# A change to a kernel

A Trainium2 kernel in raw Bass. Each change is traced through the code before it is run; then its result is given, and at the end why.

## The inputs

From the reference program:

~~~python
D_MODEL = 1024
BATCH = 1
SEQ = 512
DEPTH = 2
N_EVEN = (DEPTH + 1) // 2
N_ODD = DEPTH // 2
D_FF = 2816
RMS_EPS = 1e-6
ROPE_THETA = 10000.0
GLA_HEADS = 4
GLA_DK = 64
GLA_DV = 128
GLA_GATE_RANK = 16
GLA_GATE_TAU = 16.0
GLA_CHUNK = 64
POOL_WINDOWS = (2, 4, 8, 16)
POOL_GROUPS = 4
POOL_GROUP_DIM = 128
POOL_DIM = POOL_GROUPS * POOL_GROUP_DIM
ATT_HEADS = 8
ATT_KV_HEADS = 2
ATT_HEAD_DIM = 128
IDX_HEADS = 4
IDX_DIM = 64
TOPK_MAX = 256
Q_BLOCK = 128
EVEN_SIZES = (GLA_HEADS * GLA_DK, GLA_HEADS * GLA_DK, GLA_HEADS * GLA_DV, GLA_HEADS * GLA_DV, GLA_GATE_RANK, POOL_DIM)
EVEN_IN = sum(EVEN_SIZES)
EVEN_SPLITS = tuple(int(s) for s in np.cumsum(EVEN_SIZES)[:-1])
EVEN_MIX = GLA_HEADS * GLA_DV + POOL_DIM
ODD_SIZES = (ATT_HEADS * ATT_HEAD_DIM, ATT_KV_HEADS * ATT_HEAD_DIM, ATT_KV_HEADS * ATT_HEAD_DIM, IDX_HEADS * IDX_DIM, IDX_DIM, IDX_HEADS)
ODD_IN = sum(ODD_SIZES)
ODD_SPLITS = tuple(int(s) for s in np.cumsum(ODD_SIZES)[:-1])
CHUNK = 64
def setup_inputs(seed=0):
    out = dict(first_inputs(seed))
    for name, value in second_inputs(seed + 1).items():
        if name != "x":
            out[name + "_2"] = value
    return out
def setup_inputs(seed=0):
    import zlib
    import numpy as np
    out = dict(_drawn_inputs(seed))
    spreads = {}
    factors = {'ffn1_norm': 3.213,
     'ffn2_norm': 4.175,
     'gla_out_norm': 14.901,
     'pool_scale': 10.645,
     'final_norm': 2.782,
     'ada_b_2': 3.18,
     'a_norm_w_2': 3.113,
     'b_qn_w_2': 8.0,
     'b_kn_w_2': 8.0}
    for name, (base, spread) in spreads.items():
        noise = np.random.default_rng([zlib.crc32(name.encode()), seed]).standard_normal(out[name].shape)
        drawn = base * np.exp(spread * noise) if base else spread * noise
        out[name] = __import__('jax').numpy.asarray(drawn.astype(out[name].dtype))
    for name, factor in factors.items():
        out[name] = (out[name] * factor).astype(out[name].dtype)
    return out
~~~

## The kernel

This version passes the check below. Parts that the changes do not touch are left out, as marked.

~~~python
from contextlib import ExitStack
import concourse.bass as bass
from concourse import mybir
ALU = mybir.AluOpType
ACT = mybir.ActivationFunctionType
AX = mybir.AxisListType
F32 = mybir.dt.float32
F32R = mybir.dt.float32r
I32 = mybir.dt.int32
P = 128
T = 512
D = 1024
KT = D // P
TT = T // P
# ... lines 15 to 24 left out
GLA_CH = T // GLA_CHUNK
# ... lines 26 to 28 left out
GDN_QK, GDN_HEADS, GDN_DH, CONV = 8, 16, 128, 4
GDN_QW, GDN_VW = GDN_QK * GDN_DH, GDN_HEADS * GDN_DH
GDN_Z, GDN_B = 2 * GDN_QW + GDN_VW, 2 * GDN_QW + 2 * GDN_VW
FOX_HEADS, FOX_DH = 16, 64
INV_BLOCK = 16
INV_PART = 64
RAW, SPLIT, BANKS = 4, 4, 4
# ... lines 36 to 55 left out
        first = BASE[f"ffn{f}"][0] + AHEAD
        n += max(0, min(b - first, 4 * ADA_TURNS))
    return n
def raw_of(b):
    return b + ada_loads_before(b)
# ... lines 61 to 63 left out
class Steps:
    def __init__(self, sem, names, lead=0):
        self.sem, self.names, self.n, self.lead = sem, list(names), len(names), lead
        self.at = {name: k + 1 + lead for k, name in enumerate(self.names)}
        assert len(self.at) == self.n
        self.next = 0
    def done(self, name):
        assert self.names[self.next % self.n] == name, (name, self.names[self.next % self.n])
        self.next += 1
        return self.sem, 1
    def after(self, name, turn=0):
        return self.sem, turn * self.n + self.at[name]
    def turns_before(self, turn):
        return self.sem, turn * self.n + self.lead
def col(i, n=1, step=T):
    return bass.ds(i * step, n * step)
def first_and_second_block(nc, a, out):
    with ExitStack() as ctx:
        def sem(name):
            return ctx.enter_context(nc.semaphore(name))
        cursor = [16512]
        def sb(name, cols, dt=F32, parts=P):
            at = cursor[0]
            cursor[0] += -(-cols * 4 // 32) * 32
            return nc.alloc_sbuf_tensor_at(name, [parts, cols], dt, offset=at)
        hres = sb("hres", KT * T)
        x_hi, x_lo = sb("x_hi", KT * T, F32R), sb("x_lo", KT * T, F32R)
        w_raw = [sb(f"w_raw{s}", D) for s in range(RAW)]
        w_hi = [sb(f"w_hi{s}", D, F32R) for s in range(SPLIT)]
        w_lo = [sb(f"w_lo{s}", D, F32R) for s in range(SPLIT)]
        sumsq, rstd = sb("sumsq", T), sb("rstd", T)
        arena = cursor[0]
        cursor[0] += 48 * T * 4
        def tile(name, k, n=1, dt=F32):
            assert k + n <= 48
            return nc.alloc_sbuf_tensor_at(name, [P, n * T], dt, offset=arena + k * T * 4)
        h_hi, h_lo = tile("h_hi", 0, FT, F32R), tile("h_lo", FT, FT, F32R)
        gate_s = [tile(f"gate_s{s}", 44 + s) for s in range(2)]
        prod = [tile(f"prod{s}", 46 + s) for s in range(2)]
        xn = [tile(f"xn{s}", 46 + s) for s in range(2)]
        sq = [tile(f"sq{k}", 46 + k) for k in range(2)]
        diag = [tile(f"diag{k}", 44 + k) for k in range(2)]
        sq_w = [tile(f"sq_w{k}", 44 + k) for k in range(2)]
        sumsq_w = rstd
        ada_lo = sumsq
        ident_r, ones_r, causal_r = sb("ident_r", P, F32R), sb("ones_r", P, F32R), sb("causal_r", P, F32R)
        fox_pick = sb("fox_pick", FOX_HEADS)
        eye16, own_block = sb("eye16", INV_BLOCK), sb("own_block", INV_PART // INV_BLOCK)
        ident, ones, ones64 = sb("ident", P), sb("ones", P), sb("ones64", P)
# ... lines 113 to 117 left out
        gate_w = sb("gate_w", 256, parts=16)
# ... lines 119 to 124 left out
        eps_c, half_pi, nfox_b, dt_b, neg_a, eps2_c, eps_q = (small[:, k:k + 1] for k in range(7))
        std4, rs4 = (small[:, 56 + 8 * k:64 + 8 * k] for k in range(2))
# ... lines 127 to 134 left out
        bank = [ctx.enter_context(nc.psum_tensor(f"bank{k}", [P, T], F32)) for k in range(8)]
        w_loaded = [sem(f"w_loaded{s}") for s in range(RAW)]
        part_loaded = sem("part_loaded")
        w_hi_done = sem("w_hi_done")
        w_lo_done = sem("w_lo_done")
        block_done = sem("block_done")
# ... lines 141 to 145 left out
        eps_made, cond_made = sem("eps_made"), sem("cond_made")
        squared, sum_added = sem("squared"), sem("sum_added")
        squared_w, sum_added_w, sw_made, sw_squared = sem("squared_w"), sem("sum_added_w"), sem("sw_made"), sem("sw_squared")
# ... lines 149 to 154 stand in the diff
        ada_made, ada_added, ada_summed = sem("ada_made"), sem("ada_added"), sem("ada_summed")
        normed = sem("normed")
        mod_done = sem("mod_done")
# ... lines 158 to 160 left out
        block = ctx.enter_context(nc.Block())
        pe_, act_, dve_, pool_, sp_ = nc.tensor, nc.scalar, nc.vector, nc.gpsimd, nc.sync
        def load_raw(sp, raw, src, i=0, n=0, cols=(0, P), kts=KT):
            sp.wait_ge(w_lo_done, raw + 1 + i * n)
            dst = w_raw[raw % RAW].rearrange("p (k c) -> p k c", c=P)[:, 0:kts, cols[0]:cols[1]]
            sp.dma_start(dst, src).then_inc(w_loaded[raw % RAW], 16)
        def load(sp, b, src, i=0, n=0, cols=(0, P), kts=KT):
            load_raw(sp, raw_of(b), src, i, n, cols, kts)
        def load_parts(sp, b, before, parts):
            raw = raw_of(b)
            sp.wait_ge(w_lo_done, raw + 1)
            for k, (src, (c0, c1)) in enumerate(parts):
# ... lines 173 to 176 left out
                else:
                    sp.dma_start(dst, src).then_inc(w_loaded[raw % RAW], 16)
        def loaded(raw, i=0, n=0):
            return w_loaded[raw % RAW], 16 * (raw // RAW + 1) + i * (16 * n // RAW)
        def split_hi(act, b, i=0, n=0, raws=None):
            raw = raw_of(b)
            act.wait_ge(*loaded(raw, i, n if raws is None else raws))
            act.wait_ge(block_done, b + 1 + i * n)
            act.activation(w_hi[b % SPLIT][:], w_raw[raw % RAW][:], ACT.Copy).then_inc(w_hi_done, 1)
        def split_lo(dve, b, i=0, n=0):
# ... lines 187 to 193 stand in the diff
            for kk, kt in enumerate(kts):
                if part is not None and kk // (KT // parts) != part:
# ... lines 196 to 201 stand in the diff
                mm.then_inc(block_done, 1)
        def x_of(buf):
            return lambda kt: buf[:, kt * T:kt * T + T]
        def weight_cols(w, i, k0=0, k1=KT):
            return w.rearrange("(k p) n -> p k n", p=P)[:, k0:k1, i]
        def in_turns(eng, count, body):
            turns = count // 4
            if turns > 1:
                with eng.Fori(0, turns) as i:
# ... lines 211 to 220 left out
        def project_pe(pe, run, b0, t0, count, r=None, begun=0):
# ... lines 222 to 230 left out
            for u in range(begun, min(count, 4)):
                if u == begun and r is not None:
                    one(u, 0, 0, 0)
                    spread_pe(pe, r)
# ... lines 235 to 237 left out
            if count > 4:
                with pe.Fori(1, count // 4) as i:
                    for u in range(4):
                        one(u, i, 4)
                for u in range(count // 4 * 4, count):
# ... lines 243 to 253 stand in the diff
                dve.wait_ge(block_done, SPLIT + b0 + u + 1 + i * n)
                take(u + i * n, bank[(t0 + u) % BANKS][:]).then_inc(tile_free, 1)
            in_turns(dve, count, one)
        def cuts(kts):
            return [range(k, min(k + KT, kts)) for k in range(0, kts, KT)]
        def down_sp(sp, w, b0, kts):
            parts = cuts(kts)
            with sp.Fori(0, KT // 4) as i:
                for q in range(4):
                    for m, ks in enumerate(parts):
                        load(sp, b0 + q * len(parts) + m, weight_cols(w, bass.ds(i * (4 * P) + q * P, P), ks[0], ks[-1] + 1),
                             i, 4 * len(parts), kts=len(ks))
# ... lines 266 to 273 left out
        def down_pe(pe, b0, t0, kts, hi, lo, h_sem, h_count):
            parts = cuts(kts)
            with pe.Fori(0, KT // 4) as i:
                for q in range(4):
                    pe.wait_ge(tile_free, t0 + q + 1 + i * 4)
                    for m, ks in enumerate(parts):
                        if q == 0:
                            pe.wait_ge(h_sem, h_count - (kts - 1 - ks[-1]))
                        products(pe, b0 + q * len(parts) + m, bank[(t0 + q) % BANKS][:], x_of(hi), x_of(lo), ks,
                                 m == 0, m == len(parts) - 1, i, 4 * len(parts))
        def down_dve(dve, b0, t0, kts, scale, after=None):
            n = len(cuts(kts))
            for q in range(KT):
# ... lines 287 to 290 left out
                dve.wait_ge(block_done, SPLIT + b0 + q * n + n)
                r = hres[:, q * T:q * T + T]
                s = scale if isinstance(scale, float) else scale[:, q:q + 1]
                dve.scalar_tensor_tensor(r, bank[(t0 + q) % BANKS][:], s, r, ALU.mult, ALU.add).then_inc(tile_free, 1)
# ... lines 295 to 301 stand in the diff
                    act.wait_ge(sw_made, 1)
                if r:
# ... lines 304 to 310 stand in the diff
            act.activation((sq[k % 2] if k else sumsq)[:], x, ACT.Square).then_inc(squared, 1)
            if r == W_NORM:
                act.activation((sq_w[k % 2] if k else sumsq_w)[:], x, ACT.Square, scale=sw[:, k:k + 1]).then_inc(squared_w, 1)
# ... lines 314 to 323 stand in the diff
                    if k > 1:
# ... lines 325 to 380 stand in the diff
            act.activation(x_hi[:, x], hres[:, x], ACT.Copy, scale=gain[:, k:k + 1]).then_inc(x_hi_done, 1)
        def fold_act(act, gain, r, ready, count0):
            def after(k):
                fold_hi(act, gain, k, ready, count0)
                square_act(act, r, k, ready, count0)
            return after
        def fold_dve(dve, gain, run, ready, count0):
            def after(k):
                dve.wait_ge(ready, count0 + k)
                dve.wait_ge(x_hi_done, KT * run + k + 1)
                x = slice(k * T, k * T + T)
                dve.scalar_tensor_tensor(x_lo[:, x], hres[:, x], gain[:, k:k + 1], x_hi[:, x].bitcast(F32),
                                         ALU.mult, ALU.subtract).then_inc(x_ready, 1)
            return after
        def weights_act(act):
            act.wait_ge(sw_squared, 1)
            act.activation(sw[:], sw[:], ACT.Sqrt, bias=eps_c).then_inc(sw_made, 1)
        def folded_act(act, r):
            std_act(act, r)
            act.wait_ge(rstd_in_bank, r + 1)
            act.activation(rstd[:], bank[4][:], ACT.Copy).then_inc(rstd_done, 1)
        def folded_dve(dve, r):
# ... lines 403 to 414 stand in the diff
                hi = x_hi[:, k * T:k * T + T].bitcast(F32)
                dve.scalar_tensor_tensor(x_lo[:, k * T:k * T + T], xn[k % 2][:], shift[:, k:k + 1], hi,
                                         ALU.add, ALU.subtract).then_inc(x_ready, 1)
            for k in range(KT):
                if k >= 2:
                    low(k - 2)
                    dve.wait_ge(x_ready, KT * run + k - 1)
                dve.scalar_tensor_tensor(xn[k % 2][:], hres[:, k * T:k * T + T], gain[:, k:k + 1], bank[4][:],
                                         ALU.mult, ALU.mult).then_inc(xn_done, 1)
            low(KT - 2)
            low(KT - 1)
        def final_norm_dve(dve):
            dve.wait_ge(final_in_bank, 1)
            for k in range(KT):
                x = hres[:, k * T:k * T + T]
                dve.scalar_tensor_tensor(x, x, par[:, R_FINAL + k:R_FINAL + k + 1], bank[7][:], ALU.mult, ALU.mult).then_inc(normed, 1)
# ... lines 431 to 500 left out
        def ffn_pe(pe, f, run, r, begun=0):
# ... lines 502 to 546 left out
        def ffn_dve(dve, f, r, after, first=None):
# ... lines 548 to 581 left out
        class Gla:
# ... lines 583 to 595 left out
            e_mid, e_end, e_all, end = ([gla_cols[:, (2 * k + m) * GLA_CH:(2 * k + m + 1) * GLA_CH] for m in range(2)] for k in range(4))
# ... lines 597 to 631 left out
        def gla_pe(pe, run, r):
# ... lines 633 to 733 left out
            def part(q, kts, first, last):
# ... lines 735 to 756 left out
        def gla_act(act, r, after):
# ... lines 758 to 828 left out
            def high(h):
                act.wait_ge(*G.dve.after(f"og{h}" if h < 4 else f"pw{h - 4}"))
                act.activation(h_hi[:, h * T:h * T + T], G.out(h)[:], ACT.Copy).then_inc(*s.done(f"hi{h}"))
# ... lines 832 to 837 left out
        def gla_dve(dve, r, after):
            G, s = Gla, Gla.dve
            def taken(n):
                u = GLA_BLOCKS.index(n)
                split_lo(dve, G.b0 + u + AHEAD)
                dve.wait_ge(block_done, SPLIT + G.b0 + u + 1)
                out = G.a_lr if n == "a" else {"q": G.q, "k": G.k, "v": G.v, "g": G.g, "u": G.u}[n[0]][int(n[1])]
                dve.tensor_tensor(out[:], gla_bank(n)[:], rstd[:], ALU.mult).then_inc(tile_free, 1)
# ... lines 846 to 893 left out
            def normed(h):
                dve.wait_ge(*G.act.after(f"rs{h}"))
                dve.tensor_tensor(G.o_n[h][:], G.o_n[h][:], G.o_rs[h][:], ALU.mult).then_inc(*s.done(f"on{h}"))
# ... lines 897 to 922 left out
            def low(h):
                dve.wait_ge(*G.act.after(f"hi{h}"))
                x = slice(h * T, h * T + T)
                dve.tensor_tensor(h_lo[:, x], G.out(h)[:], h_hi[:, x].bitcast(F32), ALU.subtract).then_inc(*s.done(f"lo{h}"))
# ... lines 927 to 970 left out
        class Dsa:
# ... lines 972 to 975 left out
            bias = [tile(f"dsa_bias{t}", 16 + t, dt=F32R) for t in range(TT)]
# ... lines 977 to 979 left out
            part = [tile(f"dsa_part{m}", (47, 46)[m]) for m in range(2)]
# ... lines 981 to 1130 left out
        def dsa_act(act, r, after):
# ... lines 1132 to 1177 left out
            def high(n):
                t, _, g, _ = dsa_unit(n * DSA_GROUP)
                act.wait_ge(*H.pe.after(f"pv{n * DSA_GROUP + DSA_GROUP - 1}"))
                act.activation(by_heads(h_hi, t, g), heads3(dsa_out(n)), ACT.Copy).then_inc(*H.act.done(f"hi{n}"))
# ... lines 1182 to 1195 left out
        def dsa_dve(dve, r, after):
# ... lines 1197 to 1210 left out
            def taken(u, dst):
                split_lo(dve, S.b0 + u + AHEAD)
                dve.wait_ge(block_done, SPLIT + S.b0 + u + 1)
                dve.tensor_tensor(dst[:], bank[(S.t0 + u) % BANKS][:], rstd[:], ALU.mult).then_inc(tile_free, 1)
# ... lines 1215 to 1284 left out
            def low(n):
                t, _, g, _ = dsa_unit(n * DSA_GROUP)
                dve.wait_ge(*H.act.after(f"hi{n}"))
                dve.tensor_tensor(by_heads(h_lo, t, g), heads3(dsa_out(n)), by_heads(h_hi, t, g).bitcast(F32), ALU.subtract).then_inc(*H.dve.done(f"lo{n}"))
# ... lines 1289 to 1327 left out
        class Gdn:
            b0, t0 = BASE["gdn"]
            o_hi, o_lo = ([tile(f"gdn_o_{n}{h}", k + h, dt=F32R) for h in range(2)] for n, k in (("hi", 0), ("lo", 2)))
            gb, dec, eg_row = ([tile(f"gdn_{n}{h}", k + h) for h in range(2)] for n, k in (("gb", 4), ("dec", 6), ("eg_row", 8)))
            sq, dn_off = ([tile(f"gdn_{n}{h}", k + h) for h in range(2)] for n, k in (("sq", 10), ("dn_off", 12)))
# ... lines 1333 to 1337 left out
            zs = [tile(f"gdn_zs{h}", 18 + h) for h in range(2)]
            v_tok, kdec, qdec, attnT, E, Pw, W1, W2, W3, W5 = (
# ... lines 1340 to 1347 left out
            rows_saved, gb_loaded, out_done, halves_begun = (sem(f"gdn_{n}") for n in ("rows_saved", "gb_loaded", "out_done", "halves_begun"))
            prep_pe = Steps(sem("gdn_prep_pe"), ["turn", "last"])
            prep_act = Steps(sem("gdn_prep_act"), ["beta", "x", "ax", "ex", "ln", "ea", "eg", "egl", "kd"])
            prep_dve = Steps(sem("gdn_prep_dve"), ["sp", "g", "cum", "last_row", "beta", "gt", "diff", "neg_eg", "negb", "pick"])
            prep_pool = Steps(sem("gdn_prep_pool"), ["gates", "ones", "reset", "zero"])
        class GdnAt:
            def __init__(self, kind, m=0):
                self.kind, self.m = kind, m
                names = {"front": "q k v0 v1", "first": "q k v0 v1 z0 z1", "mid": "q k v0 v1 Oa Ob z0 z1", "last": "z0 z1 Oa Ob", "end": "Oa Ob"}[kind].split()
                self.b = Gdn.b0 + {"front": 1, "first": 5, "mid": 11 + 8 * m, "last": 59, "end": 63}[kind]
                self.t = Gdn.t0 + {"front": 1, "first": 5, "mid": 11 + 14 * m, "last": 95, "end": 105}[kind]
                self.block = {n: self.b + k for k, n in enumerate(names)}
                outs = [x for n in names for x in ([f"O{q}" for q in range(KT)] if n == "Oa" else [] if n == "Ob" else [n])]
                self.tile = {n: self.t + k for k, n in enumerate(outs)}
            def bank(self, n):
                return bank[self.tile[n] % BANKS]
            def free(self, n, i):
                return tile_free, self.tile[n] + 1 + i * 28
            def taken(self, n, i):
                return tile_free, BANKS + self.tile[n] + 1 + i * 28
            def through(self, n, i):
                return block_done, SPLIT + self.block[n] + 1 + i * 16
# ... lines 1370 to 1377 left out
        GDN_SPLITS = {"first": {"start": "q", "vc": "k", "f": "v0", "f2": "v1", "at": "z0", "end": "z1"},
                      "mid": {"start": "q", "vc": "k", "f": "v0", "f2": "v1", "at": "Oa", "vn3": "Ob", "end": "z0 z1"},
                      "last": {"start": "z0", "f": "z1", "f2": "Oa", "vn3": "Ob"}}
        GDN_STEPS = INV_BLOCK - 1
        GDN_EARLY = ("q", "k", "v0")
        class GdnNext:
            pe = Steps(sem("gdn_next_pe"), ["sum_q", "sum_k"])
            act = Steps(sem("gdn_next_act"), ["cw0", "cw1", "cs0", "cw2", "cs1", "sq_q", "sq_k", "cw3", "ss_q", "ss_k", "cs2", "cs3",
                                              "ln_q", "ln_k", "rs_q", "rs_k", "eg_0", "eg_1", "dec_0", "dec_1"])
            dve = Steps(sem("gdn_next_dve"), [f"c{n}{u}" for u in range(4) for n in "ab"])
            pool = Steps(sem("gdn_next_pool"), both(["da", "db"]) + ["n_k", "n_q"] + both(["dn", "in", "off"]))
# ... lines 1389 to 1394 stand in the diff
                       + [n for t in range(TT) for n in (both([f"ks{t}"]) if t else []) + both([f"vn{t}"])
                          + [f"{n}{t}_{h}" for h in range(2) for n in (["o", "ds"] if t < TT - 1 else ["o"])]]
                       + both(["sum"]))
            act = Steps(sem("gdn_act"), ["kc", "vc_0", "vc_1", "fa", "fb", "c", "f2a", "y", "bt", "ct"]
                        + [n for t in range(TT) for n in both([f"vn{t}"])] + both(["sq", "oc"]))
            dve = Steps(sem("gdn_dve"), both(["m", "in", "E", "at"]) + [f"{n}{k}" for k in range(GDN_STEPS) for n in ("ta", "tb")]
                        + ["P", "PT", "ga", "gb", "ha", "hb", "f2b", "va", "vb", "at"]
                        + [n for t in range(TT) for n in (both([f"r{t}"]) if t else []) + (both([f"s{t}"]) if t < TT - 1 else [])])
            pool = Steps(sem("gdn_pool"), both(["qd"]) + ["eye"] + both(["kd"]))
        def gdn_turns(eng, body):
            body(0, None, 0, GdnAt("first"))
# ... lines 1406 to 1414 left out
        def first(h):
            return bank[(4, 7)[h]]
# ... lines 1417 to 1465 left out
        def gdn_pe(pe, run):
# ... lines 1467 to 1492 left out
            def out_tile(at, i, p, q):
                pe.wait_ge(*at.free(f"O{q}", i))
                if q == 0:
                    pe.wait_ge(*GdnOut.dve.after("lo_1", p))
                out = at.bank(f"O{q}")
                for h, n in enumerate(("Oa", "Ob")):
                    b = at.block[n]
                    if q == 0:
                        pe.wait_ge(w_lo_done, RAW + raw_of(b) + 1 + i * 16)
                    x, s = slice(q * P, q * P + P), b % SPLIT
                    pe.matmul(out[:], w_hi[s][:, x], G.o_hi[h][:], start=h == 0, stop=False)
                    pe.matmul(out[:], w_hi[s][:, x], G.o_lo[h][:], start=False, stop=False)
                    mm = pe.matmul(out[:], w_lo[s][:, x], G.o_hi[h][:], start=False, stop=h == 1)
                    if q == KT - 1:
                        mm.then_inc(block_done, 1)
                if q < KT - 1:
                    mm.then_inc(G.out_done, 1)
# ... lines 1510 to 1532 left out
            def turn(j, p, i, at):
# ... lines 1534 to 1620 left out
                            pe.matmul(first(h)[:, 2 * P:3 * P], G.kdec[h][:, x], new, start=True, stop=True).then_inc(*H.pe.done(f"ds{t}_{h}"))
                    beside(f"ds{t}" if t < TT - 1 else f"o{t}")
                for h in range(2):
# ... lines 1624 to 1631 stand in the diff
        def gdn_conv(u, odd):
            return (Gdn.qT, Gdn.kT[odd], Gdn.vT[0], Gdn.vT[1])[u]
        GDN_CONV = ("q", "k", "v0", "v1")
        def gdn_act(act, after):
            G, N, H, s = Gdn, GdnNext, GdnTurn, Gdn.prep_act
            project_act(act, G.b0, 1)
            act.wait_ge(tile_free, BANKS + G.t0 + 1)
# ... lines 1639 to 1641 left out
            act.activation(G.x[r, :], G.raw[r, :], ACT.Identity, bias=dt_b[r, :]).then_inc(*s.done("x"))
            act.activation(G.ax[r, :], G.raw[r, :], ACT.Abs, bias=dt_b[r, :]).then_inc(*s.done("ax"))
            act.wait_ge(*s.after("ax"))
            act.preload_act_table_set("natural_log_exp_and_others")
            act.activation(G.ex[r, :], G.ax[r, :], ACT.Exp, scale=-1.0).then_inc(*s.done("ex"))
            act.wait_ge(*s.after("ex"))
            act.activation(G.ax[r, :], G.ex[r, :], ACT.Ln, bias=1.0).then_inc(*s.done("ln"))
            act.activation(neg_a[r, :], neg_a[r, :], ACT.Exp).then_inc(*s.done("ea"))
            def split(at, i, n):
                split_hi(act, at.block[n] + AHEAD, i, 16)
            def conv(u, j, i, at, odd):
                act.wait_ge(*at.through(GDN_CONV[u], i))
                act.activation(gdn_conv(u, odd)[:], at.bank(GDN_CONV[u])[:], ACT.Copy, scale=par[:, gdn_tap(3, u, j)]).then_inc(*N.act.done(f"cw{u}"))
            def silu(u, i, at, odd):
                x = gdn_conv(u, odd)
                act.wait_ge(*at.taken(GDN_CONV[u], i))
                act.activation(x[:], x[:], ACT.Silu).then_inc(*N.act.done(f"cs{u}"))
            def squares(j, odd, p=None):
                if p is not None:
                    act.wait_ge(*GdnOut.dve.after("lo_1", p))
                for u in range(2):
                    act.wait_ge(*N.act.after(f"cs{u}", j))
                    act.activation(G.sq[u][:], gdn_conv(u, odd)[:], ACT.Square).then_inc(*N.act.done(f"sq_{'qk'[u]}"))
            def sums(j):
                for u, n in enumerate("qk"):
                    act.wait_ge(*N.pe.after(f"sum_{n}", j))
                    act.activation(G.sq[u][:], second(u)[:], ACT.Copy).then_inc(*N.act.done(f"ss_{n}"))
            def roots(j):
                act.preload_act_table_set("natural_log_exp_and_others")
                for n, x, scale, eps in (("q", G.sq[0], GDN_DH, eps_q), ("k", G.sq[1], 1.0, eps_c)):
                    act.wait_ge(*N.act.after(f"ss_{n}", j))
                    act.activation(x[:], x[:], ACT.Ln, bias=eps, scale=float(scale)).then_inc(*N.act.done(f"ln_{n}"))
                for u, n in enumerate("qk"):
                    act.wait_ge(*N.act.after(f"ln_{n}", j))
                    act.activation(G.sq[u][:], G.sq[u][:], ACT.Exp, scale=-0.5).then_inc(*N.act.done(f"rs_{n}"))
            def gate_rows(j):
                act.wait_ge(G.gb_loaded, j * 32 + 32)
                for h in range(2):
                    act.activation(G.eg_row[h][:], G.gb[h][:], ACT.Exp).then_inc(*N.act.done(f"eg_{h}"))
# ... lines 1681 to 1708 left out
            def inverse_roots(p):
                O = GdnOut
                act.preload_act_table_set("natural_log_exp_and_others")
                for h in range(2):
                    act.wait_ge(*H.pe.after(f"sum_{h}", p))
                    act.activation(G.W5[h][:], first(h)[:], ACT.Ln, bias=eps_c, scale=1.0 / P).then_inc(*O.act.done(f"ln_{h}"))
                for h in range(2):
                    act.wait_ge(*O.act.after(f"ln_{h}", p))
                    act.activation(G.W5[h][:], G.W5[h][:], ACT.Exp, scale=-0.5).then_inc(*O.act.done(f"rs_{h}"))
# ... lines 1718 to 1721 left out
            def high(p):
                for h in range(2):
                    act.wait_ge(*GdnOut.dve.after(f"o_{h}", p))
                    act.activation(G.o_hi[h][:], G.sq[h][:], ACT.Copy).then_inc(*GdnOut.act.done(f"hi_{h}"))
            def turn(j, p, i, at):
                pe, dve, pool, own = ((lambda n, S=S: act.wait_ge(*S.after(n, j))) for S in (H.pe, H.dve, H.pool, H.act))
                odd, more = 1 - gdn_odd(at), at.kind != "last"
                def run(step, out, src, f, **kw):
# ... lines 1730 to 1774 left out
                else:
                    for h in range(2):
                        gate(h, at.through(f"z{h}", i), at.bank(f"z{h}"), (tile_free, BANKS + at.tile[f"z{h}"]))
                pe("at")
                run("ct", G.T[a, :, b], halves(first(1)[a]), ACT.Copy)
                if more:
                    sums(j + 1)
                splits("at")
# ... lines 1783 to 1788 stand in the diff
                            pe(f"o{t - 2}_{h}")
                            pe(f"ds{t - 2}_{h}")
                        run(f"vn{t}_{h}", G.W1[h][:, (1 + t % 2) * P:(2 + t % 2) * P], first(h)[:, (t % 2) * P:(t % 2) * P + P], ACT.Copy,
                            scale=G.beta[:, bass.ds((j * 2 + h) * TT + t, 1)])
                    splits(f"vn{t}")
                    if more and t == 0:
                        silu(3, i, at, odd)
                    if more and t == 1:
                        roots(j + 1)
                    if more and t == 2:
                        gate_rows(j + 1)
                for h in range(2):
                    pe(f"o{TT - 1}_{h}")
                    run(f"sq_{h}", G.W3[h][:], second(h)[:], ACT.Square)
                for h in range(2):
                    if more:
                        act.wait_ge(*N.pool.after("n_q", j + 1))
                    run(f"oc_{h}", G.sq[h][:], second(h)[:], ACT.Copy, scale=par[:, R_GDNN:R_GDNN + 1])
                if more:
                    decays(j + 1)
# ... lines 1809 to 1818 stand in the diff
                after(q)
        def gdn_dve(dve):
# ... lines 1821 to 1845 left out
            def out_tile(at, i, p, q):
                dve.wait_ge(*(at.through("Ob", i) if q == KT - 1 else (G.out_done, p * (KT - 1) + (q + 1))))
                h = hres[:, q * T:q * T + T]
                dve.scalar_tensor_tensor(h, at.bank(f"O{q}")[:], mod[:, 2 * KT + q:2 * KT + q + 1], h, ALU.mult, ALU.add).then_inc(tile_free, 1)
# ... lines 1850 to 1860 left out
            dve.tensor_tensor(G.diff, bank[5][:, 0:64], G.g, ALU.subtract).then_inc(*s.done("diff"))
# ... lines 1862 to 1873 left out
            def normed(p):
                for h in range(2):
                    dve.wait_ge(*GdnOut.act.after(f"rs_{h}", p))
                    dve.wait_ge(*H.act.after(f"oc_{h}", p))
                    dve.tensor_tensor(G.sq[h][:], G.sq[h][:], G.W5[h][:], ALU.mult).then_inc(*GdnOut.dve.done(f"on_{h}"))
            def gated(p, gates):
                for h in range(2):
                    dve.wait_ge(*GdnOut.dve.after(f"on_{h}", p))
                    dve.wait_ge(*gates[h])
                    dve.tensor_tensor(G.sq[h][:], G.sq[h][:], G.zs[h][:], ALU.mult).then_inc(*GdnOut.dve.done(f"o_{h}"))
            def low(p):
                for h in range(2):
                    dve.wait_ge(*GdnOut.act.after(f"hi_{h}", p))
                    dve.tensor_tensor(G.o_lo[h][:], G.sq[h][:], G.o_hi[h][:].bitcast(F32), ALU.subtract).then_inc(*GdnOut.dve.done(f"lo_{h}"))
            def turn(j, p, i, at):
                pe, act, pool, own = ((lambda n, S=S: dve.wait_ge(*S.after(n, j))) for S in (H.pe, H.act, H.pool, H.dve))
                odd, more = 1 - gdn_odd(at), at.kind != "last"
                def done(step):
                    return H.dve.done(step)
# ... lines 1893 to 1968 left out
                dve.tensor_copy(G.T[a, :, a], halves(first(0)[a])).then_inc(*done("at"))
# ... lines 1970 to 1972 left out
                if not more and p is not None:
                    dve.wait_ge(tile_free, BANKS + at.tile["O0"])
                    outs(0, 1)
                splits("at")
                for t in range(TT):
# ... lines 1978 to 1997 left out
                    if more:
# ... lines 1999 to 2002 left out
                splits("end")
            gdn_turns(dve, turn)
# ... lines 2005 to 2013 stand in the diff
            split(end, 0, "Ob")
        def gdn_pool(pool):
            G, N, H, s = Gdn, GdnNext, GdnTurn, Gdn.prep_pool
            pool.wait_ge(x_ready, KT * 7)
            pool.memset(G.gates[:], 0.0).then_inc(*s.done("gates"))
            pool.memset(G.reset[:], 1.0).then_inc(*s.done("ones"))
            pool.wait_ge(*s.after("ones"))
# ... lines 2021 to 2023 left out
            def front(j, odd):
# ... lines 2025 to 2027 left out
                for h in range(2):
                    pool.wait_ge(*N.pool.after(f"da_{h}", j))
                    pool.tensor_tensor(t3(G.dec[h]), t3(G.dec[h]), by_col(G.g, j * 2 + h), ALU.subtract).then_inc(*N.pool.done(f"db_{h}"))
                for u, n in ((1, "k"), (0, "q")):
                    x = gdn_conv(u, odd)
                    pool.wait_ge(*N.act.after(f"rs_{n}", j))
                    pool.tensor_tensor(x[:], x[:], G.sq[u][:], ALU.mult).then_inc(*N.pool.done(f"n_{n}"))
# ... lines 2035 to 2064 left out
        class Fox:
# ... lines 2066 to 2071 left out
            sq, sd = ([tile(f"fox_{n}{k}", t + k) for k in range(2)] for n, t in (("sq", 31), ("sd", 33)))
            p_all, pT = [tile(f"fox_p{h}", 36 + 3 * h, 3) for h in range(2)], [tile(f"fox_pT{k}", 42 + k) for k in range(2)]
            gated = tile("fox_gated", 46)
# ... lines 2075 to 2120 left out
        def fox_next_pe(pe, n, j, m, i):
            F, N = Fox, FoxNext
            k, part = divmod(n, 4)
# ... lines 2124 to 2167 left out
        def fox_next_dve(dve, n, j, m, i, scored):
# ... lines 2169 to 2172 left out
            def normed(k, x, row):
                n = "qk"[k]
                dve.wait_ge(*N.act.after(f"rs_{n}", j))
                dve.scalar_tensor_tensor(x[:], x[:], par[:, row:row + 1], F.sd[k][:], ALU.mult, ALU.mult).then_inc(*N.dve.done(f"n_{n}"))
# ... lines 2177 to 2277 left out
        def fox_act(act, after):
# ... lines 2279 to 2301 left out
            def turn(j, i, m, last):
                act.preload_act_table_set("natural_log_exp_and_others")
                for n in range(16):
                    if not last and n < 8:
                        fox_next_act(act, n, j + 1, m + 1, i, H.pe.after("s7", j))
                    if n < 8:
                        act.wait_ge(*H.dve.after(f"nm{n}", j))
                        act.activation(fox_p(n), bank[4 + n % 2][:, 0:fox_keys(n)], ACT.Exp, bias=nmax[:, n:n + 1],
                                       scale=FOX_DH ** -0.5, accum_out=rowsum[:, n:n + 1]).then_inc(*H.act.done(f"ex{n}"))
# ... lines 2311 to 2326 left out
        def fox_dve(dve, after):
# ... lines 2328 to 2331 left out
            for n in range(16):
# ... lines 2333 to 2339 left out
                if n == 9:
# ... lines 2341 to 2346 left out
                    for q in (32, 96):
                        low = dve.scalar_tensor_tensor(F.c_parts[q:q + 32, :], F.cum[q:q + 32, :], -(FOX_DH ** 0.5), F.hi48[q:q + 32, :].bitcast(F32),
# ... lines 2349 to 2521 left out
        def start_dve(dve):
# ... lines 2523 to 2534 left out
            low = fold_dve(dve, gain(R_FFN1), 0, x_taken, 1)
# ... lines 2536 to 2557 left out
        def end_sp(sp):
            for b in range(BLOCKS, BLOCKS + AHEAD):
                load(sp, b, weight_cols(a["b_w_out_2"][0], slice(0, P)))
            for t in range(TT):
                for h in range(2):
                    sp.wait_ge(out_taken[h], t + 1)
                    x = slice(h * T, h * T + T)
                    sp.dma_start(out[0, t * P:t * P + P, x], y[:, t * D + h * T:t * D + h * T + T]).then_inc(out_stored, 16)
            sp.wait_ge(out_stored, 2 * 16 * TT)
        def end_act(act, r):
            gain = par[:, R_FINAL2:R_FINAL2 + KT]
            def after(k):
                if k == KT - 1:
                    act.activation(small[:, 72 + r % 8:73 + r % 8], eps_c, ACT.Sqrt)
                act.wait_ge(tile_free, resid("fox") + k)
                x = slice(k * T, k * T + T)
                act.activation(y_T[:, x], hres[:, x], ACT.Copy, scale=gain[:, k:k + 1]).then_inc(out_normed, 1)
# ... lines 2575 to 2581 stand in the diff
                copy(y[:, x], bank[OUT_BANKS[TT * h + t]][:], rs4[:, t:t + 1]).then_inc(out_taken[h], 1)
        def end_dve(dve, r):
            rs_dve(dve, r)
# ... lines 2585 to 2675 left out
        @block.tensor
        def _(pe):
            start_pe(pe)
            ffn_pe(pe, 0, 0, 0, 2)
            pe.wait_ge(consts_made, consts_total[2])
            gla_pe(pe, 1, 1)
            ffn_pe(pe, 1, 2, 2)
# ... lines 2683 to 2693 stand in the diff
        'gla_gate_w', 'gla_gate_b', 'gla_out_norm', 'pool_w', 'pool_scale', 'even_w_out', 'odd_w_in', 'odd_w_out',
        'final_norm', 'c_2', 'norm_w_2', 'ada_w_2', 'ada_b_2', 'a_w_in_2', 'a_conv_w_2', 'a_A_log_2', 'a_dt_bias_2',
        'a_norm_w_2', 'a_w_out_2', 'b_w_in_2', 'b_f_bias_2', 'b_qn_w_2', 'b_kn_w_2', 'b_w_out_2', 'final_norm_w_2']
# ... lines 2697 to 2715 left out
~~~

## The check

Each version is built for the chip and then run in the instruction-level simulator with its race detector on. The run must end, and the outputs must be finite and agree with the reference within bounds. A version can fail by a data race, a semaphore race, a deadlock, NaN or inf, wrong values, a read of memory that it has not written, or a refusal by the build. The simulator fills memory that was never written with NaN and refuses most reads of bytes that still belong to an earlier tile.

## Change 1, to the kernel above

~~~diff
--- before.py
+++ after.py
@@ -149,6 +149,7 @@
         mean_done, std_done, rs_done = sem("mean_done"), sem("std_done"), sem("rs_done")
         diag_done, rstd_in_bank, rstd_done = sem("diag_done"), sem("rstd_in_bank"), sem("rstd_done")
         final_in_bank = sem("final_in_bank")
+        weighted_done, shift_log = sem("weighted_done"), sem("shift_log")
         xn_done, x_hi_done, x_ready = sem("xn_done"), sem("x_hi_done"), sem("x_ready")
         silu_done, prod_done = sem("silu_done"), sem("prod_done")
         h_hi_done, h_ready = sem("h_hi_done"), sem("h_ready")
@@ -187,7 +188,7 @@
             dve.wait_ge(w_hi_done, b + 1 + i * n)
             s = b % SPLIT
             dve.tensor_tensor(w_lo[s][:], w_raw[raw_of(b) % RAW][:], w_hi[s][:].bitcast(F32), ALU.subtract).then_inc(w_lo_done, 1)
-        def products(pe, b, out, rhs_hi, rhs_lo, kts, first, last, i=0, n=0, part=None, parts=2, raws=None):
+        def products(pe, b, out, rhs_hi, rhs_lo, kts, first, last, i=0, n=0, part=None, parts=2, raws=None, low=None):
             if not part:
                 pe.wait_ge(w_lo_done, RAW + raw_of(b) + 1 + i * (n if raws is None else raws))
             s = b % SPLIT
@@ -196,6 +197,8 @@
                     continue
                 w = slice(kk * P, kk * P + P)
                 for m, (lhs, rhs) in enumerate(((w_hi[s], rhs_hi), (w_hi[s], rhs_lo), (w_lo[s], rhs_hi))):
+                    if low is not None and m == 1:
+                        pe.wait_ge(x_ready, low)
                     mm = pe.matmul(out, lhs[:, w], rhs(kt), start=first and kk == 0 and m == 0,
                                    stop=last and kk == len(kts) - 1 and m == 2)
             if part is None or part == parts - 1:
@@ -243,11 +246,12 @@
                     one(u, 0, 0)
         def first_product(pe, run, b0, t0, count=1):
             for k in range(KT):
-                pe.wait_ge(x_ready, KT * run + k + 1)
+                pe.wait_ge(x_hi_done, KT * run + k + 1)
                 for u in range(count):
                     if k == 0:
                         pe.wait_ge(tile_free, t0 + u + 1)
-                    products(pe, b0 + u, bank[(t0 + u) % BANKS][:], x_of(x_hi), x_of(x_lo), range(KT), True, True, part=k, parts=KT)
+                    products(pe, b0 + u, bank[(t0 + u) % BANKS][:], x_of(x_hi), x_of(x_lo), range(KT), True, True, part=k, parts=KT,
+                             low=None if u else KT * run + k + 1)
         def project_dve(dve, b0, t0, count, take):
             def one(u, i, n):
                 split_lo(dve, b0 + u + AHEAD, i, n)
@@ -295,7 +299,14 @@
             if after:
                 after(KT - 1)
         W_NORM = 6
+        SHIFTED = (6, 7)
+        def sums_before(r):
+            return (KT - 2) * r - sum(n < r for n in SHIFTED)
+        def sums_of(r):
+            return KT - 2 - (r in SHIFTED)
         def square_act(act, r, k, ready, count0):
+            if r in SHIFTED and k == KT - 1:
+                act.preload_act_table_set("natural_log_exp_and_others")
             act.wait_ge(ready, count0 + k)
             if k == 0:
                 if r == W_NORM:
@@ -304,7 +315,7 @@
                     act.wait_ge(mean_done, r)
                 act.wait_ge(*ada_idle(r))
             if k >= 3:
-                act.wait_ge(sum_added, (KT - 2) * r + k - 2)
+                act.wait_ge(sum_added, sums_before(r) + k - 2)
                 if r == W_NORM:
                     act.wait_ge(sum_added_w, k - 2)
             x = hres[:, k * T:k * T + T]
@@ -314,10 +325,10 @@
         def ada_idle(r):
             return ada_added, 1 + 3 * 4 * ADA_TURNS * (2 if r >= W_NORM else 1 if r >= 4 else 0)
         def sums_pool(pool, r):
-            for k in range(1, KT - 1):
+            for k in range(1, sums_of(r) + 1):
                 pool.wait_ge(squared, KT * r + k + 1)
                 if k > 1:
-                    pool.wait_ge(sum_added, (KT - 2) * r + k - 1)
+                    pool.wait_ge(sum_added, sums_before(r) + k - 1)
                 pool.tensor_tensor(sumsq[:], sumsq[:], sq[k % 2][:], ALU.add).then_inc(sum_added, 1)
                 if r == W_NORM:
                     pool.wait_ge(squared_w, k + 1)
@@ -325,56 +336,53 @@
                         pool.wait_ge(sum_added_w, k - 1)
                     pool.tensor_tensor(sumsq_w[:], sumsq_w[:], sq_w[k % 2][:], ALU.add).then_inc(sum_added_w, 1)
         def mean_pe(pe, r):
-            pe.wait_ge(sum_added, (KT - 2) * (r + 1))
+            pe.wait_ge(sum_added, sums_before(r + 1))
             for t in range(TT):
                 pe.matmul(bank[4][:, t:t + 1], sumsq[:, t * P:t * P + P], ones[:, 0:1], start=t == 0, stop=False, skip_group_check=True)
-            if r == W_NORM:
-                pe.wait_ge(sum_added_w, KT - 2)
-                for t in range(TT):
-                    pe.matmul(bank[4][:, TT + t:TT + t + 1], sumsq_w[:, t * P:t * P + P], ones[:, 0:1], start=False, stop=False, skip_group_check=True)
             pe.wait_ge(squared, KT * (r + 1))
             for t in range(TT):
                 mm = pe.matmul(bank[4][:, t:t + 1], sq[1][:, t * P:t * P + P], ones[:, 0:1], start=False, stop=True, skip_group_check=True)
+            mm.then_inc(mean_done, 1)
+        def shifted_pe(pe, r):
             if r == W_NORM:
+                pe.wait_ge(sum_added_w, KT - 3)
+                pe.matmul(bank[4][:], ones[:], sumsq_w[:], start=True, stop=False)
+                pe.wait_ge(squared_w, KT - 1)
+                pe.matmul(bank[4][:], ones[:], sq_w[0][:], start=False, stop=False)
                 pe.wait_ge(squared_w, KT)
-                for t in range(TT):
-                    mm = pe.matmul(bank[4][:, TT + t:TT + t + 1], sq_w[1][:, t * P:t * P + P], ones[:, 0:1], start=False, stop=True, skip_group_check=True)
-            mm.then_inc(mean_done, 1)
+                pe.matmul(bank[4][:], ones[:], sq_w[1][:], start=False, stop=True).then_inc(weighted_done, 1)
+            out = bank[7 if r == W_NORM else 4]
+            pe.wait_ge(sum_added, sums_before(r + 1))
+            pe.matmul(out[:], ones[:], sumsq[:], start=True, stop=False)
+            pe.wait_ge(squared, KT * r + KT - 1)
+            pe.matmul(out[:], ones[:], sq[0][:], start=False, stop=False)
+            pe.wait_ge(squared, KT * (r + 1))
+            pe.matmul(out[:], ones[:], sq[1][:], start=False, stop=True).then_inc(mean_done, 1)
+        def shifted_root(act, x, eps, log, done):
+            act.activation(x[:], x[:], ACT.Ln, bias=eps, scale=1.0 / D).then_inc(shift_log, 1)
+            act.wait_ge(shift_log, log)
+            act.activation(x[:], x[:], ACT.Exp, scale=-0.5).then_inc(done, 1)
+        def scaled(r):
+            return r + 1 - sum(n <= r for n in SHIFTED)
         def std_act(act, r, warm=True):
             if warm:
                 act.activation(small[:, 72 + r % 8:73 + r % 8], eps_c, ACT.Sqrt)
             act.wait_ge(mean_done, r + 1)
-            std = act.activation(std4[:, 0:TT], bank[4][:, 0:TT], ACT.Sqrt, bias=eps_c, scale=1.0 / D)
-            if r == W_NORM:
-                std = act.activation(std4[:, TT:2 * TT], bank[4][:, TT:2 * TT], ACT.Sqrt, bias=eps2_c, scale=1.0 / D)
-            std.then_inc(std_done, 1)
+            act.activation(std4[:, 0:TT], bank[4][:, 0:TT], ACT.Sqrt, bias=eps_c, scale=1.0 / D).then_inc(std_done, 1)
         def rs_dve(dve, r):
-            dve.wait_ge(std_done, r + 1)
-            n = 2 * TT if r == W_NORM else TT
-            dve.reciprocal(rs4[:, 0:n], std4[:, 0:n]).then_inc(rs_done, 1)
-            dve.wait_ge(rs_done, r + 1)
+            dve.wait_ge(std_done, scaled(r))
+            dve.reciprocal(rs4[:, 0:TT], std4[:, 0:TT]).then_inc(rs_done, 1)
+            dve.wait_ge(rs_done, scaled(r))
         def diagonal(dve, out, cols):
             by_tile = [P, TT, P]
             return dve.tensor_tensor(out[:, :].rearrange("p (t c) -> p t c", c=P), ident[:, :].rearrange("p (t c) -> p t c", t=1).to_broadcast(by_tile),
                                      cols.rearrange("p (t c) -> p t c", c=1).to_broadcast(by_tile), ALU.mult)
         def spread_dve(dve, r):
             rs_dve(dve, r)
-            if r == W_NORM:
-                diagonal(dve, diag[0], rs4[:, TT:2 * TT]).then_inc(diag_done, 1)
-                diagonal(dve, diag[1], rs4[:, 0:TT]).then_inc(diag_done, 1)
-            else:
-                diagonal(dve, diag[0], rs4[:, 0:TT]).then_inc(diag_done, 1)
-        def spreads(r):
-            return r + 1 + (r >= W_NORM)
+            diagonal(dve, diag[0], rs4[:, 0:TT]).then_inc(diag_done, 1)
         def spread_pe(pe, r):
-            if r == W_NORM:
-                pe.wait_ge(diag_done, spreads(r) - 1)
-                pe.matmul(bank[4][:], ones[:], diag[0][:], start=True, stop=True).then_inc(rstd_in_bank, 1)
-                pe.wait_ge(diag_done, spreads(r))
-                pe.matmul(bank[7][:], ones[:], diag[1][:], start=True, stop=True).then_inc(final_in_bank, 1)
-            else:
-                pe.wait_ge(diag_done, spreads(r))
-                pe.matmul(bank[4][:], ones[:], diag[0][:], start=True, stop=True).then_inc(rstd_in_bank, 1)
+            pe.wait_ge(diag_done, r + 1)
+            pe.matmul(bank[4][:], ones[:], diag[0][:], start=True, stop=True).then_inc(rstd_in_bank, 1)
         def fold_hi(act, gain, k, ready, count0):
             act.wait_ge(ready, count0 + k)
             x = slice(k * T, k * T + T)
@@ -403,12 +411,19 @@
             spread_dve(dve, r)
             dve.wait_ge(rstd_done, r + 1)
         def norm_act(act, r, run, shift):
-            std_act(act, r)
+            if r == W_NORM:
+                act.wait_ge(weighted_done, 1)
+                shifted_root(act, bank[4], eps2_c, 1, rstd_in_bank)
+            else:
+                act.wait_ge(mean_done, r + 1)
+                shifted_root(act, bank[4], eps_c, 3, rstd_in_bank)
             for k in range(KT):
                 act.wait_ge(xn_done, KT * (run - FOLDED) + k + 1)
                 act.activation(x_hi[:, k * T:k * T + T], xn[k % 2][:], ACT.Identity, bias=shift[:, k:k + 1]).then_inc(x_hi_done, 1)
+                if r == W_NORM and k == 2:
+                    act.wait_ge(mean_done, r + 1)
+                    shifted_root(act, bank[7], eps_c, 2, final_in_bank)
         def norm_dve(dve, r, run, gain, shift):
-            spread_dve(dve, r)
             dve.wait_ge(rstd_in_bank, r + 1)
             def low(k):
                 dve.wait_ge(x_hi_done, KT * run + k + 1)
@@ -1389,6 +1404,9 @@
         class GdnOut:
             act = Steps(sem("gdn_out_act"), both(["ln", "rs", "hi"]))
             dve = Steps(sem("gdn_out_dve"), both(["on", "o", "lo"]))
+        class GdnEnd:
+            act = Steps(sem("gdn_end_act"), ["ln_0", "rs_0", "ln_1", "rs_1", "hi_0", "hi_1"])
+            dve = Steps(sem("gdn_end_dve"), ["on_0", "o_0", "on_1", "o_1", "lo_0", "lo_1"])
         class GdnTurn:
             pe = Steps(sem("gdn_pe"), ["kt", "kk", "qk", "vt_0", "vt_1"] + [f"sel{g}" for g in range(4)]
                        + ["f", "g", "c", "f2", "v", "y", "at"]
@@ -1624,8 +1642,31 @@
                     act(f"sq_{h}")
                     pe.matmul(first(h)[:], ones[:], G.W3[h][:], start=True, stop=True).then_inc(*H.pe.done(f"sum_{h}"))
             gdn_turns(pe, turn)
-            for q in range(KT):
-                out_tile(GdnAt("end"), 0, GDN_QK - 1, q)
+            at = GdnAt("end")
+            def share(q, h):
+                b, out, x = at.block[("Oa", "Ob")[h]], at.bank(f"O{q}"), slice(q * P, q * P + P)
+                if h == 0:
+                    pe.wait_ge(*at.free(f"O{q}", 0))
+                if q == 0:
+                    pe.wait_ge(w_lo_done, RAW + raw_of(b) + 1)
+                    pe.wait_ge(*GdnEnd.act.after(f"hi_{h}"))
+                s = b % SPLIT
+                pe.matmul(out[:], w_hi[s][:, x], G.o_hi[h][:], start=h == 0, stop=False)
+                mm = pe.matmul(out[:], w_lo[s][:, x], G.o_hi[h][:], start=False, stop=False)
+                if q == 0:
+                    pe.wait_ge(*GdnEnd.dve.after(f"lo_{h}"))
+                mm = pe.matmul(out[:], w_hi[s][:, x], G.o_lo[h][:], start=False, stop=h == 1)
+                if q == KT - 1:
+                    mm.then_inc(block_done, 1)
+                elif h == 1:
+                    mm.then_inc(G.out_done, 1)
+            for q in range(4):
+                share(q, 0)
+            for q in range(4):
+                share(q, 1)
+            for q in range(4, KT):
+                for h in range(2):
+                    share(q, h)
         def gdn_tap(tap, u, j):
             row = R_CONV + 32 * tap
             return bass.ds((j + row) if u == 0 else (j + (row + GDN_QK)) if u == 1 else (j * 2 + (row + 2 * GDN_QK + u - 2)), 1)
@@ -1783,6 +1824,8 @@
                 if more:
                     silu(2, i, at, odd)
                 for t in range(TT):
+                    if not more and t == TT - 1:
+                        act.preload_act_table_set("natural_log_exp_and_others")
                     for h in range(2):
                         pe(f"vn{t}_{h}")
                         if t >= 2:
@@ -1809,10 +1852,17 @@
                 splits("end")
             act.wait_ge(*G.prep_dve.after("negb"))
             gdn_turns(act, turn)
-            inverse_roots(GDN_QK - 1)
             end = GdnAt("end")
+            E = GdnEnd
+            for h in range(2):
+                act.wait_ge(*H.pe.after(f"sum_{h}", GDN_QK - 1))
+                act.activation(G.W5[h][:], first(h)[:], ACT.Ln, bias=eps_c, scale=1.0 / P).then_inc(*E.act.done(f"ln_{h}"))
+                act.wait_ge(*E.act.after(f"ln_{h}"))
+                act.activation(G.W5[h][:], G.W5[h][:], ACT.Exp, scale=-0.5).then_inc(*E.act.done(f"rs_{h}"))
+            for h in range(2):
+                act.wait_ge(*E.dve.after(f"o_{h}"))
+                act.activation(G.o_hi[h][:], G.sq[h][:], ACT.Copy).then_inc(*E.act.done(f"hi_{h}"))
             split(end, 0, "Oa")
-            high(GDN_QK - 1)
             for q in range(KT):
                 if q == KT - 1:
                     split(end, 0, "Ob")
@@ -2005,9 +2055,17 @@
             p = GDN_QK - 1
             end = GdnAt("end")
             last = GdnAt("last")
-            normed(p)
-            gated(p, [last.taken(f"z{h}", 0) for h in range(2)])
-            low(p)
+            E = GdnEnd
+            for h in range(2):
+                dve.wait_ge(*E.act.after(f"rs_{h}"))
+                dve.wait_ge(*H.act.after(f"oc_{h}", p))
+                dve.tensor_tensor(G.sq[h][:], G.sq[h][:], G.W5[h][:], ALU.mult).then_inc(*E.dve.done(f"on_{h}"))
+                dve.wait_ge(*E.dve.after(f"on_{h}"))
+                dve.wait_ge(*last.taken(f"z{h}", 0))
+                dve.tensor_tensor(G.sq[h][:], G.sq[h][:], G.zs[h][:], ALU.mult).then_inc(*E.dve.done(f"o_{h}"))
+            for h in range(2):
+                dve.wait_ge(*E.act.after(f"hi_{h}"))
+                dve.tensor_tensor(G.o_lo[h][:], G.sq[h][:], G.o_hi[h][:].bitcast(F32), ALU.subtract).then_inc(*E.dve.done(f"lo_{h}"))
             split(end, 0, "Oa")
             for q in range(KT):
                 out_tile(end, 0, p, q)
@@ -2575,7 +2633,7 @@
                 square_act(act, r, k, tile_free, resid("fox"))
             return after
         def end_rows(eng, r, h, copy):
-            eng.wait_ge(rs_done, r + 1)
+            eng.wait_ge(rs_done, scaled(r))
             for t in range(TT):
                 eng.wait_ge(out_turned, TT * h + t + 1)
                 x = slice(t * D + h * T, t * D + h * T + T)
@@ -2683,11 +2741,9 @@
             ffn_pe(pe, 2, 3, 3)
             dsa_pe(pe, 4, 4)
             ffn_pe(pe, 3, 5, 5)
-            mean_pe(pe, 6)
-            spread_pe(pe, 6)
+            shifted_pe(pe, 6)
             gdn_pe(pe, 6)
-            mean_pe(pe, 7)
-            spread_pe(pe, 7)
+            shifted_pe(pe, 7)
             fox_pe(pe, 7)
             end_pe(pe, 8)
 _INS = ['x', 'positions', 'ffn1_norm', 'ffn1_wi', 'ffn1_wo', 'mix_norm', 'ffn2_norm', 'ffn2_wi', 'ffn2_wo', 'even_w_in',
~~~

### Trace

1. The hunks in order.
   - New semaphores `weighted_done` and `shift_log`.
   - `products` gains `low`, a `x_ready` wait before the `w_hi`/`rhs_lo` matmul. `first_product` now waits on `x_hi_done`.
   - `SHIFTED = (6, 7)`, `sums_before`, `sums_of`; `square_act` preloads a table and waits on the new counts; `sums_pool` runs one addition fewer for r=6,7.
   - `mean_pe` loses its W_NORM part. `shifted_pe` does all-ones matmuls into bank 4 and bank 7. `shifted_root` runs Ln then Exp in place in PSUM.
   - `std_act`, `rs_dve`, `spread_dve`, `spread_pe` lose W_NORM; `scaled(r)` counts `std_done`/`rs_done`.
   - `norm_act` does the roots; `norm_dve` drops `spread_dve`.
   - `GdnEnd` steps; the tail of `gdn_pe`, `gdn_act`, `gdn_dve`; a preload in the last turn; `end_rows` uses `scaled(r)`; the main PE block calls `shifted_pe`.

2. Counts of `sum_added`. KT=8, so `sums_before(r)` = 6r up to r=6 (36). `sums_of(6)` = 5, so `sums_before(7)` = 41, `sums_before(8)` = 46, `sums_before(9)` = 52. For r=6 Pool runs k=1..5, waiting `squared` ≥ 48+k+1. Its increments end at 41. `square_act` at k=7 waits 36+5=41: addition 5, which read sq[1], is over, so Square 7 may write sq[1]. At k=6 it waits 40, addition 4 read sq[0]. Both are met.

3. Does the next norm overwrite `sumsq` or sq[0] early? At r=7, k=0 the ACT waits `mean_done` ≥ 7, set by the last matmul of `shifted_pe(6)`, which follows the sumsq, sq[0] and sq[1] reads in PE order. MATMULs complete in program order per the Trainium skill's TensorE page, so the reads are over. For r=8, `mean_done` ≥ 8 comes from `shifted_pe(7)`. The wait before `act.wait_ge(mean_done, r)` is unchanged.

4. `sum_added_w` and `sq_w`. Additions k=1..5 give 5 increments; `square_act` at k=7 waits `sum_added_w` ≥ 5 and at k=6 ≥ 4. PE waits `sum_added_w` ≥ KT-3 = 5, then `squared_w` ≥ 7 for sq_w[0] (k=6), then ≥ 8 for sq_w[1] (k=7). `sumsq_w` is `rstd`, whose next writer is behind `rstd_in_bank` and the chain. `sq_w` shares tiles 44 and 45 with `diag`; diag is no longer written at r=6, which removes a writer.

5. Banks. For r=6 `shifted_pe` writes bank 4 then bank 7, and `weighted_done` follows bank 4's last matmul. ACT works in bank 4 while PE fills bank 7: different banks. Is bank 7 free at that time? The old code wrote bank 7 at the same place in PE order, but after `diag_done`, which implied more elapsed waits. Bank 7's preceding users are among lines left out; `squared` of k=7 for r=6 depends on the last residual update `tile_free`, and that update follows the ffn's products, so reads of it from before those products are likely over. Bank 4 likewise. The first matmuls wait `sum_added_w` ≥ 5, i.e. residual tiles 0..5 written, whose `down` products needed all of h, so the bank reads that h came from are done. Bank 7 likely closes too.

6. `shifted_root` values. The ones-matmul gives every partition the sum over D of squares; Ln(sum/D+eps) then Exp(-0.5·) is rstd. For the weighted case bias `eps2_c` stays, as in the removed Sqrt. ACT writes fp32 PSUM in place, legal by the skill's PSUM page. The logs: r=6 `shift_log` 1 then 2; r=7 waits 3. Increments come only from ACT in that order, each wait follows its own, so the counts agree.

7. `rstd_in_bank`. Previously PE incremented it once per r, values 1..9. Now r=0..5 from `spread_pe` on PE, then ACT at r=6 (7) and r=7 (8). Can different increments meet one wait? ACT's r=6 Exp waits on `weighted_done`, whose PE matmul comes after PE's sixth increment in order. DVE waits r+1: 7 and 8. The ACT r=7 increment is behind the DVE r=6 use. Is r=8 a fold or end? `end_rows` needs `rs_done`; the body of `end_pe` is left out. Ordered.

8. `final_in_bank`. `final_norm_dve` waits ≥ 1 then reads bank 7. The ACT increments it after x_hi tile k=2, waiting `mean_done` ≥ 7. Does this ACT wait hold DVE in a cycle? DVE in `norm_dve` needs x_hi_done for `low(k-2)`; ACT at k=2 after its Identity waits only PE's `shifted_pe`, which waits `squared`, already issued. PE is not behind `gdn_pe` for those. Closed. Does DVE run `final_norm_dve` only after `norm_dve`? The normalised hres must not change before xn is formed; both are on DVE in the left out order, unchanged.

9. `norm_dve` reads bank 4 while ACT works on bank 7: different banks. ACT at `rstd_in_bank` has finished. What did the removed `spread_dve` give? `rs_dve` and a wait on `rs_done`, implying squares done. `xn` shares tiles 46, 47 with `sq`: xn[0] = tile 46 = sq[0], xn[1] = tile 47 = sq[1]. At r=6, DVE writes xn[0] once `rstd_in_bank` ≥ 7. That count follows `weighted_done`, which follows only the weighted matmuls in bank 4. PE's read of sq[0] into bank 7, `pe.matmul(out[:], ones[:], sq[0][:], ...)`, comes after the `weighted_done` matmul.

10. Is there anything that orders DVE's write of xn[0] (tile 46) after PE's read of sq[0]? DVE waits `rstd_in_bank` ≥ 7, then for k=0 goes directly to `scalar_tensor_tensor(xn[0]...)`. `rstd_in_bank` comes from ACT after `weighted_done` ≥ 1. The ACT wait `mean_done` ≥ 7 stands only after x_hi tile 2. So xn[0], xn[1], and even xn[0] for k=2 are written with nothing ordering them after the PE reads of sq[0] and sq[1]. PE increments `weighted_done` and then runs three fp32 512-column matmuls. ACT's Ln and Exp take about a microsecond together; the three fp32 matmuls take a comparable time. Absent an ordering elsewhere, this is a WAR race. The declarations are `xn = [tile(f"xn{s}", 46 + s) ...]` and `sq = [tile(f"sq{k}", 46 + k) ...]`, same bytes at arena + 46·2048.

11. Could DVE have another wait? `norm_dve` in the diff starts with `dve.wait_ge(rstd_in_bank, r + 1)`; the caller's lines are left out, and the removed `spread_dve` held waits tied to `mean_done`. A caller wait on `mean_done` is not seen. In the old code both means fell before `mean_done`, so sq was free. At r=7 the single `mean_done` precedes the root, so xn is safe there.

12. Other places. `first_product`: x_hi wait, then `low` at u=0 for m=1; for u≥1 the PE has already passed the x_ready wait. `x_hi_done` counts KT·run+k+1, matching `fold_dve`. `scaled`: r=5 gives 6, r=8 gives 7, matching seven `std_done`. `GdnEnd` orders match the loops: ACT ln_0 rs_0 ln_1 rs_1 hi_0 hi_1, DVE on_0 o_0 on_1 o_1 lo_0 lo_1. ACT ln_1 does not wait on DVE, so no cycle. `split(end,0,"Oa")` now precedes the q loop after the highs; PE share(0,0) waits on `w_lo_done`; DVE's `split(end,0,"Oa")`, of a later block, comes after low, which needs only hi. `share` for q≥4 waits `free`, released by DVE's out tiles after `G.out_done` in order; `out_done` rises for q=0..3 in h=1 passes. `Ob`'s low split: PE waits w_lo for Ob at share(0,1), while ACT splits "Ob" at q=7 only if `name` means block+AHEAD, which is the next blocks; `split_hi(act, at.block[n] + AHEAD...)` confirms it is a later block.

13. Weighing. The counts and the tail close. The pair that stays open is PE's reads of sq[0]/sq[1] for bank 7 against DVE's writes of xn[0]/xn[1] at r=6. The ordering is missing on every schedule, so a race detector should report it; wrong values would only follow from the same overlap. The forecast is a data race on tiles 46 and 47.

Verdict before the run: it fails with a data race (chance of passing: 14 in 100).

### Result

The version failed with a data race.

~~~text
RaceCondition: Single-core race (core 0)
WRITE(xn0_72) without proper synchronization with prior op READ(sq0_74) which is PE instruction #8054, but this WRITE is only synchronized with PE instructions through #8052.
Prior Instruction I-15020 :  PE Matmult wait:S[squared]>=55 out=[dt.float32@bank7_set:[[512, 128], [1, 512]]] in=[dt.float32@sq0_74_set:[[512, 128], [1, 512]], dt.float32@ones_87_set:[[128, 128], [1, 128]]] start_tensor_calc=False stop_tensor_calc=False tile_size=(128, 128) tile_position=(0, 0) 
Current Instruction I-7878 : DVE TensorScalarPtr wait:S[rstd_in_bank]>=7 out=[dt.float32@xn0_72_set:[[512, 128], [1, 512]]] in=[dt.float32@hres_49_set:[[4096, 128], [1, 512]], dt.float32@gain2_108_set+16:[[24, 128], [1, 1]], dt.float32@bank4_set:[[512, 128], [1, 512]]] op0=AluOpType.mult reverse0=False op1=AluOpType.mult reverse1=False apply_transpose=False is_tensor_scalar_addr=False is_scalar_tensor_tensor=True is_tensor_tensor_scan=False negate_second_output=False  update:S[xn_done]++1
~~~

## Trying a fix

Step 10 found it: xn0 is tile 46, shared with `sq[0]`. PE #8054 is the bank 7 matmul waiting `squared` >= 55, while DVE I-7878 is covered only through #8052 by `rstd_in_bank` >= 7. DVE needs `mean_done` before its first `xn` write, covering both tiles.

~~~diff
--- before.py
+++ after.py
@@ -425,4 +425,5 @@
                     shifted_root(act, bank[7], eps_c, 2, final_in_bank)
         def norm_dve(dve, r, run, gain, shift):
+            dve.wait_ge(mean_done, r + 1)
             dve.wait_ge(rstd_in_bank, r + 1)
             def low(k):
~~~

At r=6 `mean_done` reaches 7 on the last bank 7 matmul, after the reads of `sq[0]` and `sq[1]`, so both `xn` tiles are free. PE reaches it through squares and Pool sums only, so no cycle appears. The next increment, to 8, needs residual updates that DVE issues later. At r=7 the wait adds nothing new. The remaining risk is a second fault in the GDN tail or left-out lines that the first race hid. Chance of passing: 80 in 100.

The patched version passed the check.

The run confirms that waiting for `mean_done` closes the reported race and that no other failure of the check stood behind it; it was not run on a chip. The wait cures the fault. It gives up the overlap of the first `xn` products with the bank 7 matmuls, and it holds `xn[0]` until the read of `sq[1]` too, a little more than its own bytes need.

## Why change 1 failed

The deciding rule comes from the code and the message: a semaphore covers only what precedes its increment. In the kernel before the change, both means stood ahead of one `mean_done`. The chain `std_done`, `rs_done`, `diag_done`, `rstd_in_bank` carried that order to DVE.

The Trainium skill's architecture page calls unsynchronised access to the same memory a real hazard, so on a chip the sum in bank 7 could take overwritten squares if DVE got there before the read ended, and `final_norm_dve` would then use a wrong factor.

The trace in hindsight. The forecast was right. Steps 9 and 10 decided it and hold, as do the counts of step 2.

Step 7's "values 1..9" is unsupported: the printed calls show a spread at r=6 and r=7, while `end_pe` is left out. Step 10's timings are estimates that the ordering argument does not need. Step 11 rested on unprinted callers, and the result settles that no other wait helped. Steps 4, 5 and 8 also leaned on left-out lines; step 4's next writer of `rstd` is not shown by any printed call.

The reported race did not by itself clear the tail changes of step 12, but the patched version keeps them and passes.

To carry over. When one completion signal is split so that a consumer starts earlier, list every read and write that the old signal covered. For those now issued after the new signal, check whether the consumer writes bytes that they read or write, or reads bytes that they write, or, on another engine, touches a PSUM bank and quadrant that they touch, reads included. Each such pair needs some other ordering.
